# A change to a kernel

A Trainium2 kernel in Tile for eight cores. Each change is traced through the code before it is run; then its result is given, and at the end why.

## The inputs

From the reference program:

~~~python
D_MODEL = 1024
BATCH = 1
SEQ = 1024
DEPTH = 2
N_A = max(1, DEPTH // 2)
N_B = DEPTH - N_A
HGRN_HEADS = 8
HGRN_DK = D_MODEL // HGRN_HEADS
HGRN_DV = D_MODEL // HGRN_HEADS
HGRN_FDIM = HGRN_HEADS * HGRN_DK
HGRN_CHUNK = 16
SB_HEADS = 8
SB_HEAD_DIM = 128
SB_DIM = SB_HEADS * SB_HEAD_DIM
SB_QBLOCK = 128
PEER_HEADS = 4
PEER_NKEYS = 128
PEER_N = PEER_NKEYS * PEER_NKEYS
PEER_DK = 256
PEER_TOPK = 16
PEER_TOKEN_BLOCK = 128
NORM_EPS = 1e-6
kernel_name = 'hgrn2_stickbreak_peer_yoco'
_drawn_inputs = setup_float32
def setup_float32(seed: int = 0) -> dict:
    key = jax.random.key(0)
    ks = jax.random.split(key, 22)
    D = D_MODEL
    def nrm(k, shape, std):
        return jax.random.normal(k, shape, jnp.float32) * std
    return {
        'x': nrm(ks[0], (BATCH, SEQ, D), 1.0),
        'c': nrm(ks[1], (BATCH, D), 1.0),
        'ada_w': nrm(ks[2], (DEPTH, D, 6 * D), 0.5 * D ** -0.5),
        'ada_b': nrm(ks[3], (DEPTH, 6 * D), 0.02),
        'norm_mix_g': 1.0 + nrm(ks[4], (DEPTH, D), 0.02),
        'norm_ffn_g': 1.0 + nrm(ks[5], (DEPTH, D), 0.02),
        'hgrn_w_in': nrm(ks[6], (N_A, D, 2 * HGRN_FDIM + 2 * D), D ** -0.5),
        'hgrn_lb_logits': nrm(ks[7], (N_A + 1, HGRN_FDIM), 0.5),
        'hgrn_onorm_g': 1.0 + nrm(ks[8], (N_A, D), 0.02),
        'hgrn_w_out': nrm(ks[9], (N_A, D, D), D ** -0.5),
        'kv_ada_w': nrm(ks[10], (D, 2 * D), 0.5 * D ** -0.5),
        'kv_ada_b': nrm(ks[11], (2 * D,), 0.02),
        'kv_norm_g': 1.0 + nrm(ks[12], (D,), 0.02),
        'kv_w': nrm(ks[13], (D, 2 * SB_DIM), D ** -0.5),
        'sb_w_q': nrm(ks[14], (N_B, D, SB_DIM), D ** -0.5),
        'sb_w_out': nrm(ks[15], (N_B, SB_DIM, D), SB_DIM ** -0.5),
        'peer_w_q': nrm(ks[16], (DEPTH, D, PEER_HEADS * PEER_DK), D ** -0.5),
        'peer_subkeys': nrm(ks[17], (DEPTH, PEER_HEADS, 2, PEER_NKEYS, PEER_DK // 2), (PEER_DK // 2) ** -0.5),
        'peer_u': nrm(ks[18], (DEPTH, PEER_N, D), D ** -0.5),
        'peer_v': nrm(ks[19], (DEPTH, PEER_N, D), PEER_HEADS ** -0.5),
        'final_norm_g': 1.0 + nrm(ks[20], (D,), 0.02),
    }
def setup_float32(seed=0):
    import zlib
    import numpy as np
    out = dict(_drawn_inputs(seed))
    spreads = {}
    factors = {'norm_mix_g': 6.387,
     'norm_ffn_g': 37.152,
     'hgrn_lb_logits': 3.934,
     'hgrn_onorm_g': 8.0,
     'kv_ada_b': 6.29,
     'kv_norm_g': 28.028,
     'final_norm_g': 8.099}
    for name, (base, spread) in spreads.items():
        noise = np.random.default_rng([zlib.crc32(name.encode()), seed]).standard_normal(out[name].shape)
        drawn = base * np.exp(spread * noise) if base else spread * noise
        out[name] = __import__('jax').numpy.asarray(drawn.astype(out[name].dtype))
    for name, factor in factors.items():
        out[name] = (out[name] * factor).astype(out[name].dtype)
    return out
def setup_inputs():
    return {k: jnp.asarray(v).astype(jnp.bfloat16) for k, v in setup_float32(0).items()}
~~~

## The kernel

This version passes the check below. Parts that the changes do not touch are left out, as marked.

~~~python
import math
from contextlib import ExitStack
import concourse.bass as bass
from concourse import mybir
BF = mybir.dt.bfloat16
F32 = mybir.dt.float32
U32 = mybir.dt.uint32
A = mybir.AluOpType
AF = mybir.ActivationFunctionType
AX = mybir.AxisListType
GR = [list(range(8))]
EPS = 1e-6
ALL8 = ("core_a", "core_b", "hbm")
def input_shard_spec():
    return {
        "ada_w": (None, None, ALL8),
        "ada_b": (None, ALL8),
        "kv_ada_w": (None, ALL8),
        "kv_ada_b": (ALL8,),
        "hgrn_lb_logits": (None, ALL8),
        "hgrn_onorm_g": (None, ALL8),
        "sb_w_q": (None, None, ALL8),
    }
class _View:
    def __init__(self, t, chain, box):
        self.t, self.chain, self.box = t, chain, box
        self.dtype = t.dt
    def _add(self, m, *a, **k):
        return _View(self.t, self.chain + ((m, a, k),), self.box)
    def __getitem__(self, k):
        return self._add("__getitem__", k)
    def rearrange(self, *a, **k):
        return self._add("rearrange", *a, **k)
    def to_broadcast(self, *a, **k):
        return self._add("to_broadcast", *a, **k)
    def partition_broadcast(self, *a, **k):
        return self._add("partition_broadcast", *a, **k)
    def size(self):
        n = 1
        for lo, hi in self.box[1:]:
            n *= hi - lo
        return n
    def parts(self):
        return self.box[0][1] - self.box[0][0]
    def real(self):
        x = self.t.real
        for m, a, k in self.chain:
            x = getattr(x, m)(*a, **k)
        return x
class _Tile:
    def __init__(self, pool, shape, dt, key, bufs, real=None, make=None):
        self.pool, self.shape, self.dt, self.key, self.bufs = pool, shape, dt, key, bufs
        self.real, self.make, self.dtype = real, make, dt
        self.users = []
        self.acc = []
        self.idx = None
    def __getitem__(self, k):
# ... lines 58 to 60 left out
        for q in ks:
            if q is None:
                continue
            n = self.shape[d]
            if isinstance(q, slice):
                box.append((q.start or 0, n if q.stop is None else q.stop))
            else:
                box.append((q, q + 1))
            d += 1
        while d < len(self.shape):
            box.append((0, self.shape[d]))
            d += 1
        return _View(self, (("__getitem__", (k,), {}),), tuple(box))
class _Index:
    def __init__(self, v):
        self.v = v
class _Op:
    __slots__ = ("eng", "name", "fn", "views", "cost", "lat", "preds", "succs", "prio", "seq", "tset", "ready", "npred", "start", "fin", "tiles", "coll", "bytes", "xfer")
PE_COST = 1.08
class _Plan:
    def __init__(self):
        self.ops = []
        self.rings = {}
        self.last_gather = None
    def tile(self, pool, shape, dt, name, tag, bufs, make):
        t = _Tile(pool, shape, dt, (pool, tag), bufs, make=make)
        return t
    def add(self, eng, name, fn, writes, reads, cost, lat, tset=None, nbytes=0, coll=None):
        o = _Op()
        o.eng, o.name, o.fn, o.cost, o.lat, o.tset, o.bytes, o.coll = eng, name, fn, cost, lat, tset, nbytes, coll
        o.preds, o.succs, o.seq = {}, [], len(self.ops)
        o.tiles = []
        for v, w in [(v, False) for v in reads] + [(v, True) for v in writes]:
            t = v.t
            box = tuple((0, n) for n in t.shape) if t.pool == "psum" else v.box
            keep = []
            for p, pb, pw in t.acc:
                hit = all(a < d and c < b for (a, b), (c, d) in zip(box, pb))
                if hit and p is not o and (w or pw):
                    o.preds[p] = max(o.preds.get(p, 0), 2 if pw and not w else 1)
                covered = w and all(a <= c and d <= b for (a, b), (c, d) in zip(box, pb))
                if not covered or p is o:
                    keep.append((p, pb, pw))
            keep.append((o, box, w))
            t.acc = keep
            if t.idx is None and t.key is not None:
                ring = self.rings.setdefault(t.key, [])
                t.idx = len(ring)
                ring.append(t)
                if t.pool == "gt" and t.idx >= t.bufs:
                    for p in ring[t.idx - t.bufs].users:
                        o.preds[p] = 1
            if t not in o.tiles:
                o.tiles.append(t)
                t.users.append(o)
        self.ops.append(o)
        return o
    def order(self, later, earlier):
        later.preds.setdefault(earlier, 0)
    def run(self, emit_switch, open_pool, phases):
        ops = self.ops
        for o in ops:
            for p in o.preds:
                p.succs.append(o)
        for o in reversed(ops):
            tail = o.lat + (1.5 + o.bytes / 345e3 if o.bytes else 0.0)
            m = tail
            for s in o.succs:
                m = max(m, s.prio + (tail if s.preds[o] else 0.0))
            o.prio = m + o.cost
        pool_ops = {}
        for o in ops:
            for t in o.tiles:
                pool_ops.setdefault(t.pool, set()).add(o)
        ENG = ("PE", "ACT", "DVE", "POOL", "SP")
        free = dict.fromkeys(ENG, 0.0)
        ready = {e: [] for e in ENG}
        import heapq
        events = [0.0]
# ... lines 140 to 143 left out
        live = {}
        left = {ti: len(ti.users) for o in ops for ti in o.tiles}
        relat = {}
        done_pool = {p: len(s) for p, s in pool_ops.items()}
        pool_last = {p: 0.0 for p in pool_ops}
        seq = []
        for o in ops:
            o.npred = len(o.preds)
            o.ready = 0.0
            if not o.npred:
                ready[o.eng].append(o)
        n_done = 0
        t = 0.0
        def slot_ok(o):
            for ti in o.tiles:
                if ti.real is not None or ti in live:
                    continue
                ring = self.rings[ti.key]
# ... lines 162 to 169 left out
        while n_done < len(ops):
# ... lines 171 to 176 left out
            while again:
                again = False
                for e in ENG:
# ... lines 180 to 211 left out
                    if o.bytes:
                        b = max(t + c + 0.9, dma_free)
                        dma_free = b + o.bytes / 345e3
                        o.fin = dma_free + 0.6
                        if e == "SP":
                            dma_fin.append(o.fin)
                            heapq.heappush(events, o.fin)
                    if o.coll == "enter":
                        lock_holder = o
                    elif o.coll == "send":
                        dma_free = max(t + c + 0.7, dma_free) + o.xfer / 345e3
                        o.fin = max(o.fin, dma_free - 0.7)
                        lock_holder = None
                        lock_until = o.fin + o.lat
                        heapq.heappush(events, lock_until)
                    seq.append((t, o))
                    n_done += 1
                    again = True
                    heapq.heappush(events, free[e])
                    end = o.fin + o.lat
                    heapq.heappush(events, end)
                    for ti in o.tiles:
                        left[ti] -= 1
                        relat[ti] = max(relat.get(ti, 0.0), end)
                    for p in {ti.pool for ti in o.tiles}:
                        done_pool[p] -= 1
                        pool_last[p] = max(pool_last[p], end)
                    for s in o.succs:
                        s.npred -= 1
                        same = s.eng == o.eng and not o.bytes and o.coll is None
                        s.ready = max(s.ready, (t + c if not s.preds[o] else o.fin if same else end))
                        if not s.npred:
                            ready[s.eng].append(s)
                            heapq.heappush(events, max(s.ready, t))
        for _, o in seq:
            if not isinstance(o, _Op):
                emit_switch(o)
                continue
            for ti in o.tiles:
                if ti.real is None:
                    open_pool(ti.pool)
                    ti.real = ti.make()
            o.fn()
        return max(o.fin for o in ops)
def _resolve(x):
    if isinstance(x, _View):
        return x.real()
    if isinstance(x, _Index):
        return bass.IndirectOffsetOnAxis(x.v.real(), 0)
    return x
class _Engine:
    def __init__(self, plan, eng, real):
        self.plan, self.eng, self.real_eng = plan, eng, real
    def __getattr__(self, op):
        def call(*a, **k):
            plan, eng = self.plan, self.eng
            out = k.get("out", a[0] if a else None)
            writes = [v for v in (out, k.get("accum_out")) if isinstance(v, _View)]
            reads = []
            for v in list(a) + list(k.values()):
                if isinstance(v, _Index):
                    reads.append(v.v)
# ... lines 274 to 289 left out
            elif eng == "DVE":
                per = 1.04e-3
                if op in ("tensor_copy", "tensor_scalar", "memset") and all(v.t.pool != "psum" for v in reads):
                    per = 0.52e-3
                if op == "tensor_tensor" and all(v.dtype == BF for v in reads + writes):
                    per = 0.52e-3
                if op == "tensor_tensor_scan":
                    per = 2.08e-3
                if op in ("max", "max_index", "match_replace"):
                    n = max(v.size() for v in reads)
                if op == "tensor_reduce":
                    n = 512
                cost = 0.065 + n * per
            elif eng == "POOL":
                if op == "indirect_dma_start":
                    cost, nbytes = 0.96, 262144
                else:
                    cost = 0.1 + n * 2e-3
            else:
# ... lines 309 to 311 left out
                else:
                    nbytes = sum(v.parts() * v.size() * 2 for v in reads)
                if nbytes and isinstance(out, _View) and out.box[-1][1] - out.box[-1][0] <= 128:
                    nbytes *= 2
            def fn():
                getattr(self.real_eng, op)(*[_resolve(v) for v in a], **{q: _resolve(v) for q, v in k.items()})
            o = plan.add(eng, op, fn, writes, reads, cost, lat, tset, nbytes)
            if op == "indirect_dma_start":
                if plan.last_gather is not None:
                    plan.order(o, plan.last_gather)
                plan.last_gather = o
            return o
        return call
class _Pool:
    def __init__(self, plan, pid, bufs, real):
        self.plan, self.pid, self.bufs, self.real_pool = plan, pid, bufs, real
    def tile(self, shape, dt, name, tag=None, bufs=None):
        tag = tag or name
        bufs = bufs or self.bufs
        def make():
            return self.real_pool().tile(list(shape), dt, name=name, tag=tag, bufs=bufs)
        return self.plan.tile(self.pid, list(shape), dt, name, tag, bufs, make)
def kernel(tc, ins, outs, dbg=None):
    nc = tc.nc
    plan = _Plan()
    V, S, P, T, SY = (
        _Engine(plan, e_, r_) for e_, r_ in (("DVE", nc.vector), ("ACT", nc.scalar), ("POOL", nc.gpsimd), ("PE", nc.tensor), ("SP", nc.sync))
    )
    out = outs[0]
# ... lines 341 to 343 left out
    def open_pool(name):
        if name == "l1" and "l1" not in pools:
            pools["hg"].__exit__(None, None, None)
            pools["l1"] = tc.sbuf_pool(name="l1", bufs=1, reuse_waits="tile")
            pools["l1r"] = pools["l1"].__enter__()
    for nm_, n_ in (("cst", 1), ("wk", 2), ("sm", 2), ("gt", 5)):
        pools[nm_ + "r"] = es.enter_context(tc.sbuf_pool(name=nm_, bufs=n_))
    pools["psumr"] = es.enter_context(tc.tile_pool(name="ps", bufs=1, space=bass.MemoryType.PSUM))
    pools["hg"] = tc.sbuf_pool(name="hg", bufs=1, reuse_waits="tile")
    pools["hgr"] = pools["hg"].__enter__()
    def mkpool(name, bufs):
        return _Pool(plan, name, bufs, lambda: pools[name + "r"])
    cst, wk, sm, gt, ps, hgp, l1 = (mkpool(a_, b_) for a_, b_ in (("cst", 1), ("wk", 2), ("sm", 2), ("gt", 5), ("psum", 1), ("hg", 1), ("l1", 1)))
    pacc = ps
    def pt(shape, dt=F32, name="g", tag="m", bufs=3):
        return ps.tile(shape, dt, name=name, tag=tag, bufs=bufs)
    def pf(shape, dt=F32, name="g"):
        return pt(shape, dt, name, "f", 1)
    def pr(shape, dt=F32, name="g"):
        return pt(shape, dt, name, "r", 2)
    def dump(name, v):
        if dbg is not None:
            plan.add("SP", "dump", lambda: dbg(nc, name, v.real()), [], [v], 0.4, 0.2, None, 1000)
    idf = cst.tile([128, 128], F32, name="idf")
    P.memset(idf[:], 0.0)
    P.affine_select(out=idf[:], in_=idf[:], compare_op=A.not_equal, fill=1.0, base=0, pattern=[[-1, 128]], channel_multiplier=1)
    idb = cst.tile([128, 128], BF, name="idb")
    V.tensor_copy(idb[:], idf[:])
    vr = cst.tile([80, 128], BF, name="vr")
# ... lines 373 to 387 left out
        SY.dma_start(out=vr[n : n + rows, :], in_=ap)
# ... lines 389 to 391 left out
    def load_ada(src, ncol, tag="ada"):
        res = []
        for hh in range(4):
            t_ = wk.tile([128, 2, ncol], BF, name="ada", bufs=4, tag=tag)
            SY.dma_start(out=t_[:], in_=src[:, 2 * hh : 2 * hh + 2, :])
            res.append(t_)
        return res
    def hw(shape, name, dt=F32, bufs=1, tag=None):
        return hgp.tile(shape, dt, name=name, bufs=bufs, tag=tag or name)
    ada0 = load_ada(aw[0], 768)
    def load_x(ph):
        r = []
        for b in range(2):
            xs = hw([128, 1024], "xs", BF, 2)
            SY.dma_start(out=xs[:], in_=xv[2 * ph + b])
            r.append(xs)
        return r
    xs0 = load_x(0)
    win = []
    for j in range(4):
        t_ = gt.tile([128, 8, 128], BF, name="win", tag="ut", bufs=7)
        SY.dma_start(out=t_[:], in_=ins["hgrn_w_in"].rearrange("o (k p) n -> (o p) k n", p=128)[:, :, bass.ds(pid * 128 + 1024 * j, 128)])
        win.append(t_)
    ones = cst.tile([128, 128], F32, name="ones")
    V.memset(ones[:], 1.0)
    up = cst.tile([128, 128], F32, name="up")
    P.memset(up[:], 1.0)
    P.affine_select(out=up[:], in_=up[:], compare_op=A.is_ge, fill=0.0, base=0, pattern=[[1, 128]], channel_multiplier=-1)
    ntri = cst.tile([128, 128], F32, name="ntri")
    P.memset(ntri[:], -1.0)
    P.affine_select(out=ntri[:], in_=ntri[:], compare_op=A.is_ge, fill=0.0, base=0, pattern=[[-1, 128]], channel_multiplier=1)
    none_ = cst.tile([128, 128], F32, name="none_")
    V.memset(none_[:], -1.0)
    mneg = cst.tile([128, 128], BF, name="mneg")
    P.memset(mneg[:], 0.0)
    P.affine_select(out=mneg[:], in_=mneg[:], compare_op=A.is_gt, fill=-1e30, base=0, pattern=[[1, 128]], channel_multiplier=-1)
    Fd = cst.tile([128, 128], F32, name="Fd")
    Fb = cst.tile([128, 128], BF, name="Fb")
    V.tensor_add(Fd[:, 0:32], idf[:, 0:32], idf[:, 32:64])
    V.tensor_add(Fd[:, 0:32], Fd[:, 0:32], idf[:, 64:96])
    V.tensor_add(Fd[:, 0:32], Fd[:, 0:32], idf[:, 96:128])
    for gq in range(1, 4):
        V.tensor_copy(Fd[:, 32 * gq : 32 * gq + 32], Fd[:, 0:32])
    V.tensor_copy(Fb[:], Fd[:])
    io16 = cst.tile([128, 16], F32, name="io16")
    P.iota(io16[:], [[1, 16]], base=0, channel_multiplier=0, allow_small_or_imprecise_dtypes=True)
    epsc = cst.tile([128, 1], F32, name="epsc")
    V.memset(epsc[:], EPS)
    whi = hw([128, 8, 4, 128], "whi", BF)
    wlo = hw([128, 8, 4, 128], "wlo", BF)
    Es = [hw([128, 8, 128], f"E{i}") for i in range(2)]
    St = hw([128, 128], "St")
    vb = hw([128, 128], "vb")
    for e_ in Es:
        P.memset(e_[:], 0.0)
    V.memset(St[:], 0.0)
    wo = []
    wqr = []
    skT = []
    def load_w(nm, src, l):
        w = cst.tile([128, 8, 1024], BF, name=f"{nm}{l}", tag=nm)
        if l == 0:
            V.tensor_copy(w[:, :, 0], M0[:, :, 0])
        for k in range(8):
            SY.dma_start(out=w[:, k, :], in_=src[:, k, :])
        return w
    def load_wo(src, l):
        wo.append(load_w("wo", src.rearrange("o (k p) n -> (o p) k n", p=128), l))
    def load_peer(l):
        raw = (l1 if l else wk).tile([128, 8, 128], BF, name="skraw", tag="skraw" if l else "oh", bufs=1)
        SY.dma_start(out=raw[:], in_=ins["peer_subkeys"][l].rearrange("h q n d -> n (h q) d"))
        wqr.append(load_w("pwq", ins["peer_w_q"][l].rearrange("(k p) n -> p k n", p=128), l))
        p_ = (pr if l else pt)([128, 8, 128], BF, "skps")
        for i in range(8):
            T.transpose(p_[:, i, :], raw[:, i, :], idb[:])
        s_ = cst.tile([128, 8, 128], F32, name=f"skT{l}", tag="skT")
        S.copy(s_[:], p_[:])
        skT.append(s_)
    vps = pt([128, 80], BF, "vps")
    T.transpose(vps[:], vr[:], idb[0:80, 0:80])
    vc = cst.tile([128, 80], F32, name="vc")
    V.tensor_copy(vc[:], vps[:])
    ca = cst.tile([128, 8], F32, name="ca")
# ... lines 475 to 478 left out
    chl = cst.tile([128, 8, 2], BF, name="chl")
    V.tensor_copy(chl[:, :, 0], ca[:])
    V.tensor_sub(chl[:, :, 1], ca[:], chl[:, :, 0])
    def matvec(w, ncol, bias, name):
        p_ = pt([128, ncol, 2], F32, "mv")
        for j in range(ncol):
            for k in range(8):
                T.matmul(p_[:, j, :], w[k // 2][:, k % 2, 128 * j : 128 * j + 128], chl[:, k, :], start=(k == 0), stop=(k == 7))
        r = cst.tile([128, ncol], F32, name=name)
        V.tensor_tensor(r[:], p_[:, :, 0], bias, A.add)
        V.tensor_tensor(r[:], p_[:, :, 1], r[:], A.add)
        return r
    def collective(dst, src, **kw):
        state = {}
        def enter():
            d_ = dst.real()
            state["cm"] = tc.collective(replica_groups=GR, shared_outs=[d_], sems=1)
            state["cc"] = state["cm"].__enter__()
        def send():
            cc, d_ = state["cc"], dst.real()
            cc.remote_dma_broadcast_einops(d_, src.real(), remote_sem=cc.sems[0], **kw)
            cc.wait_inc(cc.sems[0], 16, acquire=[d_])
            state["cm"].__exit__(None, None, None)
        e_ = plan.add("POOL", "enter", enter, [dst], [], 0.35, 1.2, coll="enter")
        cur = {p for p, _, w_ in src.t.acc if w_}
        for _ in range(4):
            cur = {q for p in cur for q, kind in p.preds.items() if kind == 2} or cur
        for p in cur:
            if p is not e_:
                plan.order(e_, p)
        mb = src.parts() * src.size() * (2 if src.dtype == BF else 4) * (8 if "repeat" in kw else 1)
        plan.add("POOL", "send", send, [dst], [src], 0.35, 1.7, coll="send").xfer = mb
    def allgather(dst, src):
        collective(dst, src, repeat="R p f -> S p R f")
    def alltoall(dst, src, t):
        collective(dst, src, rearrange="R p (S t) -> S p R t", sizes={"t": t})
    m0l = matvec(ada0, 6, vc[:, off["ab"] : off["ab"] + 6], "m0l")
    M0 = cst.tile([128, 8, 6], F32, name="M0")
    allgather(M0[:], m0l[:])
    M0p = M0[:].rearrange("p r q -> p (r q)")
    m1l = cst.tile([128, 8], F32, name="m1l")
    M1 = cst.tile([128, 8, 8], F32, name="M1")
    M1p = cst.tile([128, 48], F32, name="M1p")
    KVp = cst.tile([128, 16], F32, name="KVp")
    load_wo(ins["hgrn_w_out"], 0)
    load_peer(0)
    xown = cst.tile([128, 1024], BF, name="xown")
    for ph in range(4):
        SY.dma_start(out=xown[32 * ph : 32 * ph + 32, :], in_=ins["x"][0][bass.ds(pid * 32 + 256 * ph, 32), :])
    ada1 = load_ada(aw[1], 768)
    adak = []
    for hh in range(2):
        t_ = gt.tile([128, 4, 256], BF, name="adak", tag="vt")
        SY.dma_start(out=t_[:], in_=ins["kv_ada_w"].rearrange("(k p) n -> p k n", p=128)[:, 4 * hh : 4 * hh + 4, :])
        adak += [t_[:, 0:2], t_[:, 2:4]]
    kvv = ins["kv_w"].rearrange("(k p) n -> p k n", p=128)
    kvw = []
    for j in range(3):
        t_ = gt.tile([128, 8, 128], BF, name="kvw", tag="vt")
        SY.dma_start(out=t_[:], in_=kvv[:, :, bass.ds(pid * 128 + 1024 * j, 128)] if j < 2 else ins["sb_w_q"].rearrange("o (k p) n -> (o p) k n", p=128))
        kvw.append(t_)
    def late_mods(ada1, adak):
        a = matvec(ada1, 6, vc[:, off["ab"] + 6 : off["ab"] + 12], "m1a")
        b = matvec(adak, 2, vc[:, off["kb"] : off["kb"] + 2], "m1b")
        V.tensor_copy(m1l[:, 0:6], a[:])
        V.tensor_copy(m1l[:, 6:8], b[:])
        allgather(M1[:], m1l[:])
        V.tensor_copy(M1p[:].rearrange("p (r q) -> p r q", q=6), M1[:, :, 0:6])
        V.tensor_copy(KVp[:].rearrange("p (r q) -> p r q", q=2), M1[:, :, 6:8])
    def scale_col(scale, g, name):
        r = cst.tile([128, 8], F32, name=name)
        V.scalar_tensor_tensor(r[:], scale, 1.0, g, A.add, A.mult)
        return r
    def hl_col(col, name):
        r = cst.tile([128, 8, 2], BF, name=name)
        V.tensor_copy(r[:, :, 0], col)
        V.tensor_sub(r[:, :, 1], col, r[:, :, 0])
        return r
    def shift_col(raw_cols, shl, name):
        p_ = pt([128, 2], F32, "shp")
        for k in range(8):
            T.matmul(p_[:], raw_cols(k), shl[:, k, :], start=(k == 0), stop=(k == 7))
        r = cst.tile([128, 2], F32, name=name + "t")
        V.tensor_copy(r[:], p_[:])
        b = cst.tile([128, 1], F32, name=name)
        V.tensor_add(b[:], r[:, 0:1], r[:, 1:2])
        return b
    def bcast_rows(l, Mp):
        src = sm.tile([128, 32], F32, name="bsrc", bufs=1)
# ... lines 568 to 570 left out
        V.tensor_copy(src[:, 24:32], Mp[:, 40:48])
        p_ = (pr if l else pt)([32, 128], F32, "bps")
        T.transpose(p_[:], src[:], idf[:])
        row = sm.tile([32, 128], F32, name="brow", bufs=1)
        V.tensor_copy(row[:], p_[:])
        d = _Tile("dram", [32, 128], F32, None, 1, real=nc.dram_tensor(f"brows{l}", [32, 128], F32))
        SY.dma_start(out=d[:, :], in_=row[:])
        res = []
        for j in range(4):
            t_ = cst.tile([128, 1024], F32, name=f"bc{l}_{j}", tag=f"bc{j}", bufs=2 if j == 3 else 1)
            SY.dma_start(out=t_[:], in_=d[8 * j : 8 * j + 8, :].rearrange("a b -> (a b)").partition_broadcast(128))
            res.append(t_)
        return res
    def rstd_of(ss, n_, r_, cols=1, nm="x"):
        r = sm.tile([128, cols], F32, name="rstd" + nm)
        S.activation(r[r_, :], ss[r_, :], AF.Ln, scale=1.0 / n_, bias=epsc[r_, :])
        S.activation(r[r_, :], r[r_, :], AF.Exp, scale=-0.5)
        return r
    a0 = scale_col(M0p[:, 8:16], vc[:, off["nm"] : off["nm"] + 8], "a0")
# ... lines 590 to 597 left out
    shr = wk.tile([128, 2, 8, 128], BF, name="shr", tag="h", bufs=1)
# ... lines 599 to 601 left out
    for i in range(2):
        for k in range(8):
            T.matmul(vb_p[:], shr[:, i, k, :], win[2][:, k, :], start=(i == 0 and k == 0), stop=(i == 1 and k == 7))
    V.tensor_copy(vb[:], vb_p[:])
    dl = sm.tile([128, 1], F32, name="dl")
    V.tensor_sub(dl[:], vc[:, off["lb"] : off["lb"] + 1], vc[:, off["lb"] + 1 : off["lb"] + 2])
    S.activation(dl[:], dl[:], AF.Tanh, scale=0.5)
    hol = cst.tile([128, 1], F32, name="hol")
    nhol = cst.tile([128, 1], F32, name="nhol")
    lbh = cst.tile([128, 1], F32, name="lbh")
# ... lines 612 to 614 left out
    hbf = cst.tile([128, 3], F32, name="hbf")
# ... lines 616 to 620 left out
    def hgrn(ph, xs_):
# ... lines 622 to 638 left out
        def proj(j):
            p_ = pt([128, 256], F32, "proj")
            for k in range(8):
                T.matmul(p_[:], whi[:, k, j, :], xT[:, k, :], start=(k == 0), stop=False)
                T.matmul(p_[:], wlo[:, k, j, :], xT[:, k, :], start=False, stop=(k == 7))
            t_ = hw([128, 256], f"t1_{j}")
            V.tensor_tensor(t_[:], p_[:], rb[:], A.mult)
            return t_
# ... lines 647 to 650 left out
        for i, t_ in enumerate((q, tf, gs)):
# ... lines 652 to 658 left out
        for i, (t_, b_) in ((0, (q, bq)), (2, (gs, bg))):
# ... lines 660 to 670 left out
        C = hw([128, 2, 129], "C")
# ... lines 672 to 674 left out
        D = hw([128, 2, 128], "D")
# ... lines 676 to 697 left out
        for b in range(2):
# ... lines 699 to 705 left out
            PT = hw([128, 128], "PT", F32, 2)
# ... lines 707 to 712 left out
            klT = hw([128, 128], "klT", F32, 1)
            S.copy(klT[:], klp[:])
            sup = pt([128, 128], F32, "sup")
            T.matmul(sup[:], klT[:], v[:, b, :], start=True, stop=True)
            V.scalar_tensor_tensor(St[:], St[:], dec[:, b : b + 1], sup[:], A.mult, A.add)
        osq = hw([128, 256], "osq")
        S.activation(osq[:], op[:], AF.Square)
        osp = pt([128, 256], F32, "osp")
        T.matmul(osp[:], ones[:], osq[:], start=True, stop=True)
        rr = hw([128, 256], "rr", tag="lf")
        S.activation(rr[:], osp[:], AF.Ln, scale=1.0 / 128, bias=epsc[:])
        S.activation(rr[:], rr[:], AF.Exp, scale=-0.5)
        y = wk.tile([128, 256], F32, name="y", bufs=1)
# ... lines 726 to 728 left out
    H1 = wk.tile([128, 1024], F32, name="H1", bufs=1)
    def a2a(y):
        yr = wk.tile([128, 8, 32], F32, name="yr")
        alltoall(yr[:], y[:], 32)
        return yr
    def out_proj(yr, w, base, ph, g1, nm):
        yhl = wk.tile([128, 8, 64], BF, name="yhl")
        S.copy(yhl[:, :, 0:32], yr[:])
        V.tensor_sub(yhl[:, :, 32:64], yr[:], yhl[:, :, 0:32])
        h = wk.tile([128, 1024], F32, name="h", bufs=1)
        dup = Fb if base.dtype == BF else Fd
        for nb in range(2):
            cs = slice(512 * nb, 512 * nb + 512)
            p_ = pr([64, 512], F32, "mixp")
            for k in range(8):
                T.matmul(p_[:], yhl[:, k, :], w[:, k, cs], start=(k == 0), stop=(k == 7))
            tm = wk.tile([64, 512], F32, name="tm", bufs=1)
            V.tensor_tensor(tm[:], p_[:], g1[0:64, cs], A.mult)
            f_ = pr([128, 512], F32, "fold")
            r_ = slice(32 * ph, 32 * ph + 32)
            T.matmul(f_[:], dup[r_, :], base[r_, cs], start=True, stop=False, tile_position=(32 * ph, 0))
            T.matmul(f_[:], Fd[0:64, :], tm[:], start=False, stop=True)
            S.copy(h[:, cs], f_[:])
            S.copy(H1[r_, cs], f_[r_, :])
        dump(nm, h[0:32, :])
        return h
    def norm_ss(h, junk, r_=slice(0, 128), nm="r"):
        ss = sm.tile([128, 1], F32, name="ssn" + nm)
        S.activation(junk[r_, :], h[r_, :], AF.Square, accum_out=ss[r_, :])
        return rstd_of(ss, 1024, r_, nm=nm)
    def hl_T(xn, pt, ph=0, scale=None):
        p_ = pt([128, 8, 32], F32, "xhp")
        for k in range(8):
            if scale is None:
                T.transpose(p_[:, k, :], xn[0:32, 128 * k : 128 * k + 128], idf[0:32, 0:32])
            else:
                T.matmul(p_[:, k, :], xn[32 * ph : 32 * ph + 32, 128 * k : 128 * k + 128], scale[32 * ph : 32 * ph + 32, :], start=True, stop=True, tile_position=(32 * ph, 0))
        XT = wk.tile([128, 8, 2, 32], BF, name="XT", tag="XT" if scale is None else "XTs", bufs=2 if scale is None else 4)
        S.copy(XT[:, :, 0, :], p_[:])
        V.tensor_sub(XT[:, :, 1, :], p_[:], XT[:, :, 0, :])
        return XT
    def route(l, h, bc):
        g1, A2, B2, g2 = bc
        xn = wk.tile([128, 1024], F32, name="xn", bufs=3)
        rs = norm_ss(h, xn)
        V.scalar_tensor_tensor(xn[:], h[:], rs[:], A2[:], A.mult, A.mult)
        V.tensor_tensor(xn[:], xn[:], B2[:], A.add)
        XT = hl_T(xn, pr)
        qp = pr([128, 8, 32], F32, "qp")
        for nb in range(2):
            p_ = pr([64, 512], F32, "qrow")
            for k in range(8):
                T.matmul(p_[:], XT[:, k].rearrange("p a b -> p (a b)"), wqr[l][:, k, 512 * nb : 512 * nb + 512], start=(k == 0), stop=(k == 7))
            qs = wk.tile([64, 512], F32, name="qs", bufs=1)
            S.copy(qs[:], p_[:])
            for i in range(4):
                T.matmul(qp[:, 4 * nb + i, :], qs[:, 128 * i : 128 * i + 128], Fd[0:64, 0:32], start=True, stop=True)
        qT = wk.tile([128, 8, 32], F32, name="qT", bufs=1)
        S.copy(qT[:], qp[:])
        scp = pr([128, 2, 128], F32, "scp")
        for g in range(4):
            for s_ in range(2):
                T.matmul(scp[32 * g : 32 * g + 32, s_, :], qT[:, 2 * g + s_, :], skT[l][:, 2 * g + s_, :], start=True, stop=True, tile_position=(0, 32 * g))
        sc = wk.tile([128, 2, 128], F32, name="sc", bufs=1)
        S.copy(sc[:], scp[:])
        s16 = sm.tile([128, 2, 16], F32, name="s16")
        i16 = sm.tile([128, 2, 16], U32, name="i16")
        for j in range(2):
            V.max(s16[:, j, 0:8], sc[:, j, :])
            V.max_index(i16[:, j, 0:8], s16[:, j, 0:8], sc[:, j, :])
            V.match_replace(sc[:, j, :], s16[:, j, 0:8], sc[:, j, :], -3e38)
            V.max(s16[:, j, 8:16], sc[:, j, :])
            V.max_index(i16[:, j, 8:16], s16[:, j, 8:16], sc[:, j, :])
        cand = wk.tile([128, 256], F32, name="cand", bufs=1)
        best = sm.tile([128, 16], F32, name="best")
        flat = sm.tile([128, 16], U32, name="flat")
# ... lines 805 to 809 left out
        )
        V.max(best[:, 0:8], cand[:])
        V.max_index(flat[:, 0:8], best[:, 0:8], cand[:])
        V.match_replace(cand[:], best[:, 0:8], cand[:], -3e38)
        V.max(best[:, 8:16], cand[:])
        V.max_index(flat[:, 8:16], best[:, 8:16], cand[:])
        i16f = sm.tile([128, 2, 16], F32, name="i16f")
# ... lines 817 to 819 left out
        ab = sm.tile([128, 2, 16], U32, name="ab")
        V.tensor_scalar(ab[:, 0], flat[:], 4, None, A.logical_shift_right)
        V.tensor_scalar(ab[:, 1], flat[:], 15, None, A.bitwise_and)
        abf = sm.tile([128, 2, 16], F32, name="abf")
        V.tensor_copy(abf[:], ab[:])
        ee = sm.tile([128, 2, 16], F32, name="ee")
        oh = wk.tile([128, 2, 16, 16], F32, name="oh", tag="oh", bufs=1)
# ... lines 827 to 830 left out
        ex = sm.tile([128, 16], U32, name="ex", bufs=3)
        V.scalar_tensor_tensor(ex[:], ee[:, 0], 128.0, ee[:, 1], A.mult, A.add)
        nb_ = sm.tile([128, 1], F32, name="nb_")
        V.tensor_scalar(nb_[:], best[:, 0:1], -1.0, None, A.mult)
        gate = sm.tile([128, 16], F32, name="gate", bufs=3)
        gsum = sm.tile([128, 1], F32, name="gsum")
# ... lines 837 to 839 left out
        if l:
            xd = wk.tile([128, 1024], BF, name="xd", bufs=2)
# ... lines 842 to 846 left out
    def gather(l, ph, rt, bc, nm):
        xd, ex, gate = rt
        g2 = bc[3]
        hid = sm.tile([128, 16], F32, name="hid")
        V.memset(hid[:], 0.0)
        for e_ in range(16):
            ut = gt.tile([128, 1024], BF, name="ut", bufs=7)
            P.indirect_dma_start(ut[:], None, uv[0], _Index(ex[:, e_ : e_ + 1]))
            if l and e_ % 2:
                V.tensor_tensor(ut[:], xd[:], ut[:], A.mult)
                S.activation(ut[:], ut[:], AF.Copy, accum_out=hid[:, e_ : e_ + 1])
            else:
                V.scalar_tensor_tensor(ut[:], xd[:], 1.0, ut[:], A.mult, A.mult, accum_out=hid[:, e_ : e_ + 1])
        w = sm.tile([128, 16], F32, name="w")
        S.activation(w[:], hid[:], AF.Gelu)
        V.tensor_tensor(w[:], gate[:], w[:], A.mult)
        np_ = 1 if l else 2
        M = 32 * np_
        wl = gt.tile([128, 16, np_, 32], BF, name="wl", bufs=1)
        wb = sm.tile([128, 16, 2], BF, name="wb")
        V.tensor_copy(wb[:, :, 0], w[:])
        if np_ == 2:
            V.tensor_sub(wb[:, :, 1], w[:], wb[:, :, 0])
        for i in range(np_):
            V.tensor_tensor(wl[:, :, i, :], Fb[:, None, 0:32].to_broadcast([128, 16, 32]), wb[:, :, i : i + 1].to_broadcast([128, 16, 32]), A.mult)
        acc = pacc.tile([64, 1024], F32, name="acc")
        for e_ in range(16):
            vt = gt.tile([128, 1024], BF, name="vt")
            P.indirect_dma_start(vt[:], None, uv[1], _Index(ex[:, e_ : e_ + 1]))
            for nb in range(2):
                T.matmul(acc[0:M, 512 * nb : 512 * nb + 512], wl[:, e_].rearrange("p a b -> p (a b)"), vt[:, 512 * nb : 512 * nb + 512], start=(e_ == 0), stop=(e_ == 15))
        r_ = slice(32 * ph, 32 * ph + 32)
        h2 = H1
        for nb in range(2):
            cs = slice(512 * nb, 512 * nb + 512)
            tm = wk.tile([64, 512], F32, name="tg", bufs=1)
            V.tensor_tensor(tm[0:M, :], acc[0:M, cs], g2[0:M, cs], A.mult)
            f_ = pt([128, 512], F32, "fold2", "f", 1)
            T.matmul(f_[r_, :], Fd[0:M, 0:32], tm[0:M, :], start=True, stop=True, tile_position=(0, 32 * ph))
            V.tensor_tensor(H1[r_, cs], H1[r_, cs], f_[r_, :], A.add)
        dump(nm, h2[r_, :])
        return h2
    def prep1():
        a1 = scale_col(M1p[:, 8:16], vc[:, off["nm"] + 8 : off["nm"] + 16], "a1")
        sh1 = hl_col(M1p[:, 0:8], "sh1")
        ak = scale_col(KVp[:, 8:16], vc[:, off["nk"] : off["nk"] + 8], "ak")
        shk = hl_col(KVp[:, 0:8], "shk")
        hl = [[wk.tile([128, 4, 3, 128], BF, name=f"k{n_}{i}", tag="ada", bufs=4) for i in range(2)] for n_ in ("hi", "lo")]
        for k in range(8):
            for j, a in ((0, ak), (1, ak), (2, a1)):
                hi, lo = (t_[k // 4][:, k % 4, j, :] for t_ in hl)
                S.activation(hi, kvw[j][:, k], AF.Copy, scale=a[:, k : k + 1])
                V.scalar_tensor_tensor(lo, kvw[j][:, k], a[:, k : k + 1], hi, A.mult, A.subtract)
        bk = shift_col(lambda k: kvw[0][:, k, :], shk, "bk")
        bv = shift_col(lambda k: kvw[1][:, k, :], shk, "bv")
        bqq = shift_col(lambda k: kvw[2][:, k, :], sh1, "bqq")
        isq = 1.0 / math.sqrt(128.0)
        V.tensor_scalar(bqq[:], bqq[:], isq, None, A.mult)
# ... lines 905 to 909 left out
    def share(ph):
        r_ = slice(32 * ph, 32 * ph + 32)
        rs = norm_ss(H1, wk.tile([128, 1024], BF, name="junka", bufs=1), r_, "a")
        dr = sm.tile([128, 32], F32, name="dr")
        V.tensor_scalar(dr[r_, :], Fd[r_, 0:32], rs[r_, :], None, A.mult)
        XT = hl_T(H1, pf, ph, dr)
        XTs[ph] = XT
    def ag(ph):
        G = l1.tile([128, 8, 8, 2, 32], BF, name="G", bufs=2)
        allgather(G[:].rearrange("p r k i t -> p r (k i t)"), XTs[ph][:].rearrange("p k i t -> p (k i t)"))
        Gs[ph] = G
    ys = {}
    def A0(ph, xs_=None):
        ys[0, ph] = a2a(hgrn(ph, xs_ or load_x(ph)))
    def B0(ph):
        hs[0, ph] = out_proj(ys[0, ph], wo[0], xown, ph, bc0[0], f"h0a{ph}")
        rts[0, ph] = route(0, hs[0, ph], bc0)
    def C0(ph):
        gather(0, ph, rts[0, ph], bc0, f"h0b{ph}")
        share(ph)
# ... lines 930 to 939 left out
    gfin = l1.tile([128, 1024], BF, name="gfin")
    SY.dma_start(out=gfin[:], in_=ins["final_norm_g"][:].partition_broadcast(128))
    ag(0)
    ag(1)
    kT = l1.tile([128, 8, 128], F32, name="kT")
    vh = l1.tile([128, 8, 128], BF, name="vh")
    vl = l1.tile([128, 8, 128], BF, name="vl")
    def attn(ph):
        G = Gs[ph]
        def proj(j):
            p_ = pt([128, 256], F32, "proj1")
            n_ = 0
            for k in range(8):
                for (w_, i) in ((0, 0), (1, 0), (0, 1)):
                    T.matmul(p_[:].rearrange("p (r t) -> p r t", t=32), hl1[w_][k // 4][:, k % 4, j, :], G[:, :, k, i, :], start=(n_ == 0), stop=(n_ == 23))
                    n_ += 1
            return p_
# ... lines 957 to 960 left out
        qT = l1.tile([128, 256], F32, name="qT1")
        S.activation(qT[:], pq[:], AF.Identity, bias=bqq[:], scale=1.0 / math.sqrt(128.0))
        pv = proj(1)
        vT = l1.tile([128, 256], F32, name="vT1")
# ... lines 965 to 970 left out
        acc = l1.tile([128, 256], F32, name="cacc")
# ... lines 972 to 974 left out
        for j in range(nblk - 1, -1, -1):
# ... lines 976 to 982 left out
            mn = l1.tile([128, 256], F32, name="mn", bufs=2)
# ... lines 984 to 986 left out
            sp_ = l1.tile([128, 256], F32, name="spl", bufs=2)
# ... lines 988 to 992 left out
            at = l1.tile([128, 256], BF, name="at", bufs=8)
# ... lines 994 to 1005 left out
        y = wk.tile([128, 256], F32, name="y", bufs=1)
        S.copy(y[:], po[:])
        return y
    def A1(ph):
        ys[1, ph] = a2a(attn(ph))
    def B1(ph):
        hs[1, ph] = out_proj(ys[1, ph], wo[1], H1, ph, bc1[0], f"h1a{ph}")
        rts[1, ph] = route(1, hs[1, ph], bc1)
    def C1(ph):
        gather(1, ph, rts[1, ph], bc1, f"h1b{ph}")
        r_ = slice(32 * ph, 32 * ph + 32)
        fo = l1.tile([128, 1024], BF, name="fo")
        rs = norm_ss(H1, fo, r_, "f")
        V.scalar_tensor_tensor(fo[r_, :], H1[r_, :], rs[r_, :], gfin[r_, :], A.mult, A.mult)
        for nb in range(2):
            cs = slice(512 * nb, 512 * nb + 512)
            fg = l1.tile([128, 8, 512], BF, name="fg", tag="big")
            allgather(fg[r_], fo[r_, cs])
            SY.dma_start(out=out[0][256 * ph : 256 * ph + 256, cs].rearrange("(r t) d -> t r d", t=32), in_=fg[r_])
# ... lines 1025 to 1045 left out
        est = plan.run(lambda set_: nc.scalar.preload_act_table_set(set_), open_pool, (("hg", "l1"),))
# ... lines 1047 to 1051 left out
~~~

## The check

Each version is built for the chip and then run in the instruction-level simulator with its race detector on. The run must end, and the outputs must be finite and agree with the reference within bounds. A version can fail by a data race, a semaphore race, a deadlock, NaN or inf, wrong values, a read of memory that it has not written, or a refusal by the build. The simulator fills memory that was never written with NaN and refuses most reads of bytes that still belong to an earlier tile. Tile gives a tile its slot at its first write; tiles of one tag take their slots in the order in which the code first writes them, while other ready work may be reordered; a deadlock over slots is found when the kernel is built. The race detector takes semaphore waits and drains, with what follows from them, as order. Queue order serves between TensorE's matmuls and transposes, except in the row-tile case below; on another engine it does not order a compute instruction's write after an earlier compute instruction's read, whatever the distance. It also counts as data races, when nothing orders them, two engines on one PSUM bank and 32-partition quadrant, reads included; two matmuls from different row tiles of one tiling mode into one bank and quadrant; and two Pool instructions in which different Q7 cores both read or both write the same 16 partitions, the cores being counted from each operand's start partition. A wait on an engine's compute instruction covers its earlier compute instructions. Most reads of SBUF or PSUM bytes last written under another tensor's name are refused, padding included.

## Change 1, to the kernel above

~~~diff
--- before.py
+++ after.py
@@ -76,12 +76,12 @@
         self.v = v
 class _Op:
     __slots__ = ("eng", "name", "fn", "views", "cost", "lat", "preds", "succs", "prio", "seq", "tset", "ready", "npred", "start", "fin", "tiles", "coll", "bytes", "xfer")
-PE_COST = 1.08
+PE_COST = 1.2
 class _Plan:
     def __init__(self):
         self.ops = []
         self.rings = {}
-        self.last_gather = None
+        self.gathers = {}
     def tile(self, pool, shape, dt, name, tag, bufs, make):
         t = _Tile(pool, shape, dt, (pool, tag), bufs, make=make)
         return t
@@ -122,12 +122,33 @@
         for o in ops:
             for p in o.preds:
                 p.succs.append(o)
-        for o in reversed(ops):
+        us, vs = self.gathers["ut"], self.gathers["vt"]
+        chain = us[:16]
+        for i in range(len(vs)):
+            chain += [vs[i]] + us[i + 16 : i + 17]
+        nxt = dict(zip(chain, chain[1:]))
+        for o in ops:
+            o.prio = None
+        def level(o):
             tail = o.lat + (1.5 + o.bytes / 345e3 if o.bytes else 0.0)
             m = tail
             for s in o.succs:
                 m = max(m, s.prio + (tail if s.preds[o] else 0.0))
+            if o in nxt:
+                m = max(m, nxt[o].prio)
             o.prio = m + o.cost
+        deg = {o: len(o.succs) + (o in nxt) for o in ops}
+        prv = {b: a for a, b in nxt.items()}
+        todo = [o for o in ops if not deg[o]]
+        while todo:
+            o = todo.pop()
+            level(o)
+            for p in list(o.preds) + ([prv[o]] if o in prv else []):
+                deg[p] -= 1
+                if not deg[p]:
+                    todo.append(p)
+        if any(o.prio is None for o in ops):
+            raise RuntimeError("cyclic order")
         pool_ops = {}
         for o in ops:
             for t in o.tiles:
@@ -239,7 +260,7 @@
                     for s in o.succs:
                         s.npred -= 1
                         same = s.eng == o.eng and not o.bytes and o.coll is None
-                        s.ready = max(s.ready, (t + c if not s.preds[o] else o.fin if same else end))
+                        s.ready = max(s.ready, (t + c if not s.preds[o] else o.fin + (0.13 if s.preds[o] == 2 and o.eng != "PE" else 0.0) if same else end))
                         if not s.npred:
                             ready[s.eng].append(s)
                             heapq.heappush(events, max(s.ready, t))
@@ -317,9 +338,10 @@
                 getattr(self.real_eng, op)(*[_resolve(v) for v in a], **{q: _resolve(v) for q, v in k.items()})
             o = plan.add(eng, op, fn, writes, reads, cost, lat, tset, nbytes)
             if op == "indirect_dma_start":
-                if plan.last_gather is not None:
-                    plan.order(o, plan.last_gather)
-                plan.last_gather = o
+                g = plan.gathers.setdefault(out.t.key[1], [])
+                if g:
+                    plan.order(o, g[-1])
+                g.append(o)
             return o
         return call
 class _Pool:
@@ -528,13 +550,13 @@
     ada1 = load_ada(aw[1], 768)
     adak = []
     for hh in range(2):
-        t_ = gt.tile([128, 4, 256], BF, name="adak", tag="vt")
+        t_ = gt.tile([128, 4, 256], BF, name="adak", tag="vt", bufs=7)
         SY.dma_start(out=t_[:], in_=ins["kv_ada_w"].rearrange("(k p) n -> p k n", p=128)[:, 4 * hh : 4 * hh + 4, :])
         adak += [t_[:, 0:2], t_[:, 2:4]]
     kvv = ins["kv_w"].rearrange("(k p) n -> p k n", p=128)
     kvw = []
     for j in range(3):
-        t_ = gt.tile([128, 8, 128], BF, name="kvw", tag="vt")
+        t_ = gt.tile([128, 8, 128], BF, name="kvw", tag="vt", bufs=7)
         SY.dma_start(out=t_[:], in_=kvv[:, :, bass.ds(pid * 128 + 1024 * j, 128)] if j < 2 else ins["sb_w_q"].rearrange("o (k p) n -> (o p) k n", p=128))
         kvw.append(t_)
     def late_mods(ada1, adak):
@@ -577,8 +599,14 @@
         SY.dma_start(out=d[:, :], in_=row[:])
         res = []
         for j in range(4):
-            t_ = cst.tile([128, 1024], F32, name=f"bc{l}_{j}", tag=f"bc{j}", bufs=2 if j == 3 else 1)
-            SY.dma_start(out=t_[:], in_=d[8 * j : 8 * j + 8, :].rearrange("a b -> (a b)").partition_broadcast(128))
+            half = j in (0, 3)
+            t_ = cst.tile([128, 512 if half else 1024], F32, name=f"bc{l}_{j}", tag=f"bc{j}", bufs=2 if j == 3 else 1)
+            if half:
+                m_ = 32 if (l and j) else 64
+                for nb in range(2):
+                    SY.dma_start(out=t_[m_ * nb : m_ * nb + m_, :], in_=d[8 * j + 4 * nb : 8 * j + 4 * nb + 4, :].rearrange("a b -> (a b)").partition_broadcast(m_))
+            else:
+                SY.dma_start(out=t_[:], in_=d[8 * j : 8 * j + 8, :].rearrange("a b -> (a b)").partition_broadcast(128))
             res.append(t_)
         return res
     def rstd_of(ss, n_, r_, cols=1, nm="x"):
@@ -737,17 +765,20 @@
         V.tensor_sub(yhl[:, :, 32:64], yr[:], yhl[:, :, 0:32])
         h = wk.tile([128, 1024], F32, name="h", bufs=1)
         dup = Fb if base.dtype == BF else Fd
+        p_ = pr([128, 512], F32, "mixp")
+        for nb in range(2):
+            hp = slice(64 * nb, 64 * nb + 64)
+            for k in range(8):
+                T.matmul(p_[hp, :], yhl[:, k, :], w[:, k, 512 * nb : 512 * nb + 512], start=(k == 0), stop=(k == 7), tile_position=(0, 64 * nb))
+        tm = wk.tile([128, 512], F32, name="tm", bufs=1)
+        V.tensor_tensor(tm[:], p_[:], g1[:], A.mult)
+        r_ = slice(32 * ph, 32 * ph + 32)
         for nb in range(2):
             cs = slice(512 * nb, 512 * nb + 512)
-            p_ = pr([64, 512], F32, "mixp")
-            for k in range(8):
-                T.matmul(p_[:], yhl[:, k, :], w[:, k, cs], start=(k == 0), stop=(k == 7))
-            tm = wk.tile([64, 512], F32, name="tm", bufs=1)
-            V.tensor_tensor(tm[:], p_[:], g1[0:64, cs], A.mult)
+            hp = slice(64 * nb, 64 * nb + 64)
             f_ = pr([128, 512], F32, "fold")
-            r_ = slice(32 * ph, 32 * ph + 32)
             T.matmul(f_[:], dup[r_, :], base[r_, cs], start=True, stop=False, tile_position=(32 * ph, 0))
-            T.matmul(f_[:], Fd[0:64, :], tm[:], start=False, stop=True)
+            T.matmul(f_[:], Fd[hp, :], tm[hp, :], start=False, stop=True, tile_position=(64 * nb, 0))
             S.copy(h[:, cs], f_[:])
             S.copy(H1[r_, cs], f_[r_, :])
         dump(nm, h[0:32, :])
@@ -775,14 +806,17 @@
         V.tensor_tensor(xn[:], xn[:], B2[:], A.add)
         XT = hl_T(xn, pr)
         qp = pr([128, 8, 32], F32, "qp")
+        p_ = pr([128, 512], F32, "qrow")
         for nb in range(2):
-            p_ = pr([64, 512], F32, "qrow")
+            hp = slice(64 * nb, 64 * nb + 64)
             for k in range(8):
-                T.matmul(p_[:], XT[:, k].rearrange("p a b -> p (a b)"), wqr[l][:, k, 512 * nb : 512 * nb + 512], start=(k == 0), stop=(k == 7))
-            qs = wk.tile([64, 512], F32, name="qs", bufs=1)
-            S.copy(qs[:], p_[:])
+                T.matmul(p_[hp, :], XT[:, k].rearrange("p a b -> p (a b)"), wqr[l][:, k, 512 * nb : 512 * nb + 512], start=(k == 0), stop=(k == 7), tile_position=(0, 64 * nb))
+        qs = wk.tile([128, 512], F32, name="qs", bufs=1)
+        for nb in range(2):
+            hp = slice(64 * nb, 64 * nb + 64)
+            S.copy(qs[hp, :], p_[hp, :])
             for i in range(4):
-                T.matmul(qp[:, 4 * nb + i, :], qs[:, 128 * i : 128 * i + 128], Fd[0:64, 0:32], start=True, stop=True)
+                T.matmul(qp[:, 4 * nb + i, :], qs[hp, 128 * i : 128 * i + 128], Fd[hp, 0:32], start=True, stop=True, tile_position=(64 * nb, 0))
         qT = wk.tile([128, 8, 32], F32, name="qT", bufs=1)
         S.copy(qT[:], qp[:])
         scp = pr([128, 2, 128], F32, "scp")
@@ -869,20 +903,21 @@
             V.tensor_sub(wb[:, :, 1], w[:], wb[:, :, 0])
         for i in range(np_):
             V.tensor_tensor(wl[:, :, i, :], Fb[:, None, 0:32].to_broadcast([128, 16, 32]), wb[:, :, i : i + 1].to_broadcast([128, 16, 32]), A.mult)
-        acc = pacc.tile([64, 1024], F32, name="acc")
+        acc = pacc.tile([128, 512], F32, name="acc")
         for e_ in range(16):
-            vt = gt.tile([128, 1024], BF, name="vt")
+            vt = gt.tile([128, 1024], BF, name="vt", bufs=7)
             P.indirect_dma_start(vt[:], None, uv[1], _Index(ex[:, e_ : e_ + 1]))
             for nb in range(2):
-                T.matmul(acc[0:M, 512 * nb : 512 * nb + 512], wl[:, e_].rearrange("p a b -> p (a b)"), vt[:, 512 * nb : 512 * nb + 512], start=(e_ == 0), stop=(e_ == 15))
+                T.matmul(acc[M * nb : M * nb + M, :], wl[:, e_].rearrange("p a b -> p (a b)"), vt[:, 512 * nb : 512 * nb + 512], start=(e_ == 0), stop=(e_ == 15), tile_position=(0, M * nb))
         r_ = slice(32 * ph, 32 * ph + 32)
         h2 = H1
+        tm = wk.tile([128, 512], F32, name="tg", bufs=1)
+        V.tensor_tensor(tm[0 : 2 * M, :], acc[0 : 2 * M, :], g2[0 : 2 * M, :], A.mult)
         for nb in range(2):
             cs = slice(512 * nb, 512 * nb + 512)
-            tm = wk.tile([64, 512], F32, name="tg", bufs=1)
-            V.tensor_tensor(tm[0:M, :], acc[0:M, cs], g2[0:M, cs], A.mult)
+            hp = slice(M * nb, M * nb + M)
             f_ = pt([128, 512], F32, "fold2", "f", 1)
-            T.matmul(f_[r_, :], Fd[0:M, 0:32], tm[0:M, :], start=True, stop=True, tile_position=(0, 32 * ph))
+            T.matmul(f_[r_, :], Fd[hp, 0:32], tm[hp, :], start=True, stop=True, tile_position=(M * nb, 32 * ph))
             V.tensor_tensor(H1[r_, cs], H1[r_, cs], f_[r_, :], A.add)
         dump(nm, h2[r_, :])
         return h2
~~~

### Trace

1. The diff, hunk by hunk.
 - `PE_COST` and `gathers`: planner constants; one gather list per tag instead of one global chain.
 - `run`: priorities now come from a topological walk with an added `chain` of `us` and `vs`; an unfinished walk raises "cyclic order".
 - `s.ready`: 0.13 added in the time estimate only.
 - `call`: `plan.order` links a gather only to the last gather of the same tag.
 - Tag `vt` in `gt`: 5 to 7 slots for `adak`, `kvw` and `vt`.
 - `bcast_rows`: `bc0` and `bc3` become [128, 512], with column halves stacked on partitions.
 - `out_proj`: `p_` becomes [128, 512] with column tiles 0 and 64; `tm` is stacked; the fold matmul uses row tile 64*nb.
 - `route`: `p_` and `qs` are stacked to 128 partitions; the `qp` matmuls use row tile 64*nb.
 - `gather`: `acc` becomes [128, 512], `tg` is stacked, and `fold2` uses row tile M*nb.

2. Priority walk. There are two layers of four phases with 16 gathers, so `us` and `vs` hold 128 each. The chain is us[0..15], vs[0], us[16], vs[1], ..., vs[111], us[127], vs[112], ..., vs[127]. Does the double edge us[0]→us[1] break the degree count? `deg` is `len(o.succs) + (o in nxt)`, and the loop decrements once for `preds` and once for `prv`. The counts agree.

3. Can the chain close a cycle? It puts us[64] (layer 1, phase 0) before vs[49] (layer 0, phase 3). us[64] needs `route(1)` of phase 0, which needs `H1` rows 0:32 from phase 0's gather and `ag(0)`. Those depend on vs[0..15]. `H1` is tracked by box, so rows of phase 3 do not enter. The ring edges are only in `gt`: us[64] waits for users of an earlier `ut` tile, which need no vs[49]. Part of `run`, `prep1` and `attn` is left out; the printed lines show no cycle.

4. Slots. `vt` takes 7 × 2048 B, which is 4096 B more than before. `bc0` gives back 2048 B and `bc3` with two slots gives back 4096 B. `tm`, `tg` and `qs` keep 2048 B per partition. SBUF use shrinks, and `acc` drops from two banks to one. Every printed `vt` request now says `bufs=7`, so the ring edge `t.idx - t.bufs` matches the pool.

5. `bcast_rows` contents. For j=0, `m_` is 64: partitions 0:64 hold columns 0:512 and 64:128 hold columns 512:1024. For j=3 at l=0 it is also 64, with M=64. For j=3 at l=1, `m_` is 32, so partitions 0:64 are written; `gather` reads `g2[0 : 2 * M]` with M=32, hence 0:64. No unwritten partition is read.

6. `out_proj`. The first group writes `p_[0:64]` with `tile_position=(0, 0)`, the second `p_[64:128]` with `(0, 64)`. Does the second `start` clear the first group's bits? The Trainium skill's PSUM page states that the zero region is the bank times the quadrants written, and quadrants 0-1 and 2-3 are disjoint. These are column tiles of one row range, so no row-tile conflict arises. `tm = p_ * g1` has one PSUM input and one SBUF input, both from partition 0.

7. The fold: `dup[r_, :]` is a 32-row matmul at row 32*ph; `Fd[hp, :]` is a 64-row matmul at row 64*nb, both into the whole of `f_`. Are these different row tiles of one tiling mode? They are 32-row and 64-row tiles, so two modes, and the check counts only one mode. The two `nb` trips use separate `fold` tiles. `Fd[p, c]` is 1 where p and c agree modulo 32, so rows 64:128 serve as well as 0:64. This does not fall under the stated rule.

8. `route`, stacking. `p_[hp]` for nb=0 and 1 again uses column tiles 0 and 64; both groups are finished before the copies in data order. `S.copy(qs[hp, :], p_[hp, :])` fills qs[0:64], then qs[64:128].

9. `route`, the `qp` matmuls. `qp` is [128, 8, 32] F32, 8*32*4 = 1024 B per partition, one bank, one tile. Trip nb=0 issues `T.matmul(qp[:, 4 * nb + i, :], qs[hp, ...], Fd[hp, 0:32], ..., tile_position=(64 * nb, 0))` for i=0..3: K=64 at row tile 0, output of 128 partitions, columns 0:128. Trip nb=1 issues i=0..3 with K=64 at row tile 64, output of the same 128 partitions, columns 128:256. Both have a 64×128 tile, hence one tiling mode, different row tiles, the same bank and all four quadrants. Previously both trips used row tile 0, where queue order was enough.

10. Does anything order trip 0 before trip 1? Trip 1's first matmul waits for the ACT copy of qs[64:128]. That copy reads `p_[64:128]`, produced by the `qrow` matmuls, and writes partitions that trip 0 does not read. Neither operand depends on a `qp` matmul of trip 0. So the wait reaches back to `qrow` and the copies, not to trip 0's matmuls. The planner does add a predecessor, since a `psum` box covers the whole tile and both write `qp`; but `order`/`preds` only decide the emission sequence, and both are on PE.

11. Could Tile add a wait of its own? Two TensorE instructions in one bank get queue order only, which is not enough across row tiles of one tiling mode. The PSUM page of the Trainium skill gives the hardware side: two TensorE writes from different row tiles into one bank and quadrant collide, with software left to synchronise. The disjoint columns do not help, as the rule is by bank and quadrant.

12. Could an unrelated instruction order them by chance? One way would be an ACT op waiting on a PE op later than trip 0, followed on ACT by the copy of qs[64:128]. That copy is ready at the same moment as the copy of qs[0:64], since both read one finished `p_`, so such an insertion is unlikely. It would also have to occur in all eight calls of `route`.

13. `gather`. `acc[M*nb : M*nb+M]` uses column tiles 0 and 64 (l=0) or 0 and 32 (l=1): separate quadrants, so `start` at e_=0 is harmless. `fold2` changes row tile with nb, but `f_` has tag `f` with one slot, so trip 1's tile waits for the `V.tensor_tensor` that read trip 0's result. That read waits for trip 0's matmul, so this pair is ordered, unlike `qp`.

14. Weighing. Values, bounds, layouts and space come out right, and the regrouped gathers show no cycle. The one fault is in `route`: the two row tiles at 0 and 64 write the single `qp` bank with only queue order between them. It is met at the first `route` call, in layer 0 phase 0, almost regardless of schedule. The forecast is a data race between TensorE writes to `qp`.

Verdict before the run: it fails with a data race (chance of passing: 9 in 100).

### Result

The version failed with a data race.

~~~text
concourse.bass_interp.WorkerRaceCondition: Worker process crashed during simulation: 1 (exit code 1), 2 (exit code 1), 3 (exit code 1), 4 (exit code 1), 5 (exit code 1), 6 (exit code 1), 7 (exit code 1), 8 (exit code 1)
Worker 1 raised bass_rust.PsumBankConflict: PSUM bank conflict (core 0): PE WRITE(qp_1275) and the earlier PE WRITE(qp_1275) both use PSUM bank 4, partitions 0-31, and nothing orders them: the earlier instruction is PE instruction #924 and engine PE is only synchronized with PE instructions through #919. PSUM collision: two Tensor Engine matmuls from different row tiles (stationary operands at SBUF partitions 0 and 64, tiling mode 64x128) write the same PSUM bank quadrant (partitions 0-127 and 0-127) without ordering. The PE array runs different row tiles of one tiling mode concurrently; on tr [cut]
Prior Instruction I-1281 :  PE Matmult out=[dt.float32@qp_1275_set+96:[[256, 128], [1, 32]]] in=[dt.float32@Fd_152_set:[[128, 64], [1, 32]], dt.float32@qs_1256_set+384:[[512, 64], [1, 128]]] start_tensor_calc=True stop_tensor_calc=True tile_size=(64, 128) tile_position=(0, 0)  layer=timed_kernel
Current Instruction I-1283 :  PE Matmult wait:S[Activation_88]>=153 out=[dt.float32@qp_1275_set+128:[[256, 128], [1, 32]]] in=[dt.float32@Fd_152_set+8192:[[128, 64], [1, 32]], dt.float32@qs_1256_set+32768:[[512, 64], [1, 128]]] start_tensor_calc=True stop_tensor_calc=True tile_size=(64, 128) tile_position=(64, 0)  layer=timed_kernel
Prior Instruction Traceback:
File "kernel.py", line 1081, in kernel
est = plan.run(lambda set_: nc.scalar.preload_act_table_set(set_), open_pool, (("hg", "l1"),))
File "kernel.py", line 275, in run
o.fn()
File "kernel.py", line 338, in fn
getattr(self.real_eng, op)(*[_resolve(v) for v in a], **{q: _resolve(v) for q, v in k.items()})
~~~

## Trying a fix

Steps 9 to 11 found this fault. In `qp_1275`, #924 at offset 96 is trip 0's `i=3` from partition 0; the write at offset 128 is trip 1's `i=0` from partition 64. Its `Activation_88` wait reaches only #919. Here each row tile gets its own PSUM tile.

~~~diff
--- before.py
+++ after.py
@@ -806,5 +806,5 @@
         V.tensor_tensor(xn[:], xn[:], B2[:], A.add)
         XT = hl_T(xn, pr)
-        qp = pr([128, 8, 32], F32, "qp")
+        qT = wk.tile([128, 8, 32], F32, name="qT", bufs=1)
         p_ = pr([128, 512], F32, "qrow")
         for nb in range(2):
@@ -816,8 +816,8 @@
             hp = slice(64 * nb, 64 * nb + 64)
             S.copy(qs[hp, :], p_[hp, :])
+            qp = pr([128, 4, 32], F32, "qp")
             for i in range(4):
-                T.matmul(qp[:, 4 * nb + i, :], qs[hp, 128 * i : 128 * i + 128], Fd[hp, 0:32], start=True, stop=True, tile_position=(64 * nb, 0))
-        qT = wk.tile([128, 8, 32], F32, name="qT", bufs=1)
-        S.copy(qT[:], qp[:])
+                T.matmul(qp[:, i, :], qs[hp, 128 * i : 128 * i + 128], Fd[hp, 0:32], start=True, stop=True, tile_position=(64 * nb, 0))
+            S.copy(qT[:, 4 * nb : 4 * nb + 4, :], qp[:])
         scp = pr([128, 2, 128], F32, "scp")
         for g in range(4):
~~~

Each trip now writes its own bank. Tag `r` keeps two slots: the first `qp` follows `xhp`, the second takes the slot of `qrow`, whose two reads come before it, and `scp` takes the first `qp` slot after its copy. No cycle shows and PSUM does not grow. The remaining risk is a later fault in `gather`, whose new row tiles had not yet run, or in the changed schedule. Chance of passing: 82 in 100.

The patched version passed the check.

The run confirms the cure: the patched version passed and was not run on a chip. Each trip's `qp` tile has its own bank, so the two row tiles need no wait between them. Both stay in use; the price is a further tile through the two slots of tag `r` and a second copy into `qT`. The forecast's worry about `gather` did not come true, though no run tested its hunk alone. The printed code shows no other place to mend.

## Why change 1 failed

The deciding rule comes from the check's text: TensorE queue order does not serve across row tiles of one tiling mode that write one PSUM bank and quadrant. Before the change both trips used partitions 0:64, hence one row tile, and queue order was enough.

A chip would raise the collision too if the two overlap. The Trainium skill's PSUM page measured error 1004 at four or more fp32 columns per matmul, and these write 32. Not run on a chip.

The trace in hindsight. The forecast was right, by the true cause; steps 9 to 11 decided it.

One slip: step 1 says 0.13 is added "in the time estimate only". `s.ready` is also pushed into `events`, in the loop that appends to `seq`, and instructions are emitted in `seq` order.

Recounted and sound: 1024 B for `qp`; 4096 B more for `vt` against 6144 B returned; 128 gathers per list.

The build settles the planner-cycle doubt of step 3, which left out parts of `run`, `prep1` and `attn`. Step 12's "unlikely" was a guess; the race report shows that no such wait covered the pair it names. The first stop left the values unchecked; the patched version passed the whole check with the change's fold, `acc` and `fold2` forms kept.

To carry over. When matmuls are moved onto stacked partitions, check whether those with different stationary start partitions still write one PSUM bank and quadrant; if so, look for a wait that covers the earlier matmul itself, since TensorE queue order does not serve across row tiles of one tiling mode.
